# A block with windowed pooling and gated linear recurrence branches

A Trainium2 kernel in Tile, and a series of changes to it. Each change is traced through the code, then its result is given.

The kernel works through 2048 tokens in two passes of 1024, each pass in halves of 512 columns. Weight items are loaded by `SP` into `wr` tiles, split into high and low F32R parts in `whl` tiles, and handed out in a fixed order by `take`; each product is three matmuls into PSUM, and most projections use seven block products in place of eight. Per head, `quad` runs the projections while `tick` advances the `hgrn` generators, and `htick` also runs `behind_heads` steps in which `row_factors` forms weight combinations and stores them in DRAM tiles kept in `scr`. Semaphores follow from tracked tile accesses, each tag shares a fixed number of slots in first-write order, and `gated` additionally sets the issue order of loads behind the last store.

## The inputs

The reference program's inputs, by name, type and shape:

~~~text
x: float32 [1, 2048, 1024]
c: float32 [1, 1024]
w_ada: float32 [1, 1024, 3072]
b_ada: float32 [1, 3072]
g_pre: float32 [1, 1024]
g_post: float32 [1, 1024]
w_in: float32 [1, 1024, 7168]
pool_w: float32 [1, 4, 128, 128]
pool_scale: float32 [1, 512]
lb_logits: float32 [1, 1024]
hgrn_norm_g: float32 [1, 128]
w_pool_o: float32 [1, 512, 1024]
w_hgrn_o: float32 [1, 1024, 1024]
w_out: float32 [1, 1024, 1024]
~~~

## The kernel

This version passes the check below. Parts that the changes do not touch are left out, as marked.

~~~python
from contextlib import ExitStack, nullcontext
import numpy as np
import concourse.bass as bass
import concourse.tile as tile
from concourse import mybir
from concourse._compat import with_exitstack
F32 = mybir.dt.float32
F32R = mybir.dt.float32r
BF16 = mybir.dt.bfloat16
U8 = mybir.dt.uint8
I32 = mybir.dt.int32
AF = mybir.ActivationFunctionType
ALU = mybir.AluOpType
AX = mybir.AxisListType
MUL, ADD, SUB, MAX, MIN = ALU.mult, ALU.add, ALU.subtract, ALU.max, ALU.min
P = 128
SEQ = 2048
D = 1024
T = 512
NT = T // P
NB = T // 32
NPASS = SEQ // 1024
KT = D // P
NH = 8
NG = 4
WINDOWS = (2, 4, 8, 16)
HALO = 16
EPS = 1e-6
O_PV, O_PG, O_Q, O_F, O_I, O_G, O_MP, O_MH = 0, 512, 1024, 2048, 3072, 4096, 5120, 6144
LOOK = 4
MASK_W = P + 2 * 64 + 5 * NT * 64
NU = 76
GAP = 5
FAST_V, FAST_Y = True, True
ORDER_IN = ("x0", "x1", "h0", "h1", "x2", "h2", "h3", "x3", "h4", "h5", "h6", "h7")
KINDS = (("m", "gp"), ("gp", "m"))
def _constants():
    s = np.arange(P)[:, None]
    t = np.arange(P)[None, :]
    def odd(h):
        return np.array([i for i in range(P) if (i // h) % 2 == 1])
    cols = []
    def add(full, idx, reps=NT):
        m = full[:, idx] if idx is not None else full
        cols.append(np.tile(m, (1, reps)))
    add(s == t, None, 1)
    add(s == t - 1, odd(1))
    for h in (2, 8):
        add((s // (2 * h) == t // (2 * h)) & (s % (2 * h) < h), odd(h))
        b = (s // (4 * h) == t // (4 * h))
        r = NT if h == 2 else 1
        add(b & (s % (4 * h) >= h) & (s % (4 * h) < 2 * h), odd(2 * h), r)
        add(b & (s % (4 * h) < h), odd(2 * h), r)
    mask = np.concatenate(cols, axis=1).astype(np.int32)
    cnt = np.ones((P, NG * HALO), np.float32)
    for g, w in enumerate(WINDOWS):
        for i in range(HALO):
            cnt[:, g * HALO + i] = 1.0 / min(i + 1, w)
    return {"ident": np.eye(P, dtype=np.float32), "mask": mask, "icnt": cnt}
@with_exitstack
def tile_block(ctx: ExitStack, tc: tile.TileContext, x, c, w_ada, b_ada, g_pre, g_post, w_in,
               pool_w, pool_scale, lb_logits, hgrn_norm_g, w_pool_o, w_hgrn_o, w_out,
               ident_d, mask_d, icnt_d, w_pv_t, x_t, out):
    nc = tc.nc
    V, A, G, PE, SP = nc.vector, nc.scalar, nc.gpsimd, nc.tensor, nc.sync
    x, out = x[0], out[0]
    w_ada, w_in = w_ada[0], w_in[0]
    w_pool_o, w_hgrn_o, w_out, pool_w = w_pool_o[0], w_hgrn_o[0], w_out[0], pool_w[0]
    cst = ctx.enter_context(tc.tile_pool(name="cst", bufs=1))
    wrp = ctx.enter_context(tc.tile_pool(name="wrp", bufs=7))
    wp = ctx.enter_context(tc.tile_pool(name="wp", bufs=LOOK))
    up = ctx.enter_context(tc.tile_pool(name="up", bufs=NU))
    vp = ctx.enter_context(tc.tile_pool(name="vp", bufs=2))
    qp = ctx.enter_context(tc.tile_pool(name="qp", bufs=5))
    sp = ctx.enter_context(tc.tile_pool(name="sp", bufs=4))
    dp = ctx.enter_context(tc.tile_pool(name="dp", bufs=1, space=bass.MemoryType.DRAM))
    pj = ctx.enter_context(tc.tile_pool(name="pj", bufs=4, space=bass.MemoryType.PSUM))
    ph = ctx.enter_context(tc.tile_pool(name="ph", bufs=1, space=bass.MemoryType.PSUM))
    px = ctx.enter_context(tc.tile_pool(name="px", bufs=2, space=bass.MemoryType.PSUM))
    def utile(name, dt=F32):
        return up.tile([P, T], dt, tag="u", name=name)
    def dram(name, shape):
        return dp.tile(shape, F32, name=name, tag=name)
    def after(ins):
        return tc.issue_after(ins.ins) if ins is not None else nullcontext()
    last = {"st": None}
    state = {"prep": 0, "use": 0, "pre": 0}
    outs = []
    def store(key, dst, src):
        last["st"] = SP.dma_start(dst, src)
    def gated(dst, src, key=None):
        with after(last["st"]):
            return SP.dma_start(dst, src)
    ident = cst.tile([P, P], F32, name="ident")
# ... lines 95 to 105 left out
    mask = cst.tile([P, MASK_W], U8, name="mask")
    icnt = cst.tile([P, NG * HALO], F32, name="icnt")
# ... lines 108 to 114 left out
    pst = px.tile([P, T], F32, tag="px", name="pst")
    PE.transpose(pst[:, 0:48], rows, ident[0:48, 0:48])
    vec = cst.tile([P, 48], F32, name="vec")
    V.tensor_copy(vec, pst[:, 0:48])
    def col(nm, i=None):
        a, b = idx[nm]
        return vec[:, a:b] if i is None else vec[:, a + i:a + i + 1]
    small = cst.tile([P, 64], F32, name="small")
# ... lines 123 to 133 left out
    V.tensor_tensor(cact, col("c"), csg, op=MUL)
    mh = cst.tile([P, 8], F32, name="mh")
    G.memset(mh, -0.5)
    ko = "(k p) n -> p k n"
    items = []
    made = {}
    scr = {}
    ready = []
    def split(src32, hi, lo, e=None):
        return A.copy(hi, src32), (e or V).tensor_tensor(lo, src32, hi.bitcast(F32), op=SUB)
    def raw_load(name, srcs):
        raw = wrp.tile([P, T], F32, tag="wr", name=f"wr{name}")
        SP.dma_start(raw if srcs[1] is None else raw.rearrange("p (k n) -> p k n", n=srcs[1]), srcs[0])
        return raw
    def item_tile(name):
        return wp.tile([P, 2 * T], F32R, tag="whl", name=f"whl{name}")
    def item_split(name, raw):
        w = item_tile(name)
        split(raw, w[:, 0:T], w[:, T:2 * T])
        return w
    def keep(key, w, again):
        if again:
            scr[key] = dram("scr_" + "_".join(map(str, key)), [P, 2 * T])
            store(key, scr[key], w.bitcast(F32))
    def again(key, name):
        w = item_tile(name)
        SP.dma_start(w.bitcast(F32), scr[key])
        return w
    def plain_item(key, src, n, keep_it):
        def make():
            name = f"{len(ready)}"
            if key in scr:
                return [again(key, name)]
            w = item_split(name, early.pop(key) if key in early else raw_load(name, (src, n)))
            keep(key, w, keep_it)
            return [w]
        items.append((1, make, None))
    def quad_items(key, oa, ob, keep_it):
        def make():
            base = len(ready)
            if (key, 0) in scr:
                return [lambda i=i: again((key, i), f"{base + i}") for i in range(7)]
            r = {}
            def ld(nm, o, half):
                s = w_in[:, o:o + P].rearrange("(i two p) n -> two p i n", p=P, two=2)[half]
                r[nm] = raw_load(f"{base}{nm}", (s, P))
            def one(i, nm):
                w = item_split(f"{base + i}", r[nm])
                keep((key, i), w, keep_it)
                return w
            def f0():
                if key in made:
                    r["11"], r["12"] = made.pop(key)
                else:
                    ld("11", oa, 0)
                ld("21", ob, 0)
                ld("22", ob, 1)
                if "12" not in r:
                    ld("12", oa, 1)
                return one(0, "11")
            def f1():
                r["s1"] = wrp.tile([P, T], F32, tag="wr", name=f"wr{base}s1")
                V.tensor_tensor(r["s1"], r["21"], r["22"], op=ADD)
                return one(1, "s1")
            def f2():
                V.tensor_tensor(r["21"], r["11"], r["21"], op=SUB)
                V.tensor_tensor(r["11"], r["s1"], r["11"], op=SUB)
                return one(2, "11")
            def f3():
                w = one(3, "12")
                V.tensor_tensor(r["12"], r["12"], r["11"], op=SUB)
                return w
            return [f0, f1, f2, f3, lambda: one(4, "21"), lambda: one(5, "12"), lambda: one(6, "22")]
        items.append((7, make, None))
    def row_factors(key, src, e, whole=(), skip=()):
        steps = []
        for i in range(4):
            r = {}
            def ld(i=i, r=r):
                for nm, k, z in (("11", 0, 0), ("21", 0, 1), ("12", 1, 0), ("22", 1, 1)):
                    r[nm] = utile(f"ra{key}{i}{nm}")
                    SP.dma_start(r[nm], src[(2 * i + k) * P:(2 * i + k + 1) * P, z * T:(z + 1) * T])
            def put(f, nm, i=i, r=r):
                if f in whole:
                    scr[key, f, i] = dram(f"scr_{key}_{f}_{i}", [P, T])
                    store((key, f, i), scr[key, f, i], r[nm])
                    return
                w = [utile(f"rf{key}{f}{i}{z}", F32R) for z in range(2)]
                split(r[nm], w[0], w[1], e)
                scr[key, f, i] = dram(f"scr_{key}_{f}_{i}", [P, 2 * T])
                for z in range(2):
                    store((key, f, i), scr[key, f, i][:, z * T:(z + 1) * T], w[z].bitcast(F32))
            def sums(r=r, i=i):
                r["s1"] = utile(f"rs{key}{i}")
                tt(r["s1"], r["21"], r["22"], op=ADD, e=e)
            def sub(o, a, b, r=r):
                tt(r[o], r[a], r[b], op=SUB, e=e)
            nop = lambda: None
            todo = [(None, ld), (None, nop),
                    (0, lambda put=put: put(0, "11")),
                    (None, sums),
                    (1, lambda put=put: put(1, "12")),
                    (2, lambda put=put: put(2, "s1")),
                    (None, lambda sub=sub: sub("21", "11", "21")),
                    (None, lambda sub=sub: sub("11", "s1", "11")),
                    (3, lambda put=put: put(3, "11")),
                    (4, lambda put=put: put(4, "21")),
                    (None, lambda sub=sub: sub("12", "12", "11")),
                    (5, lambda put=put: put(5, "12")),
                    (6, lambda put=put: put(6, "22"))]
            steps += [g for f, g in todo if f not in skip]
        return steps
    early = {}
    pending = []
    def prep():
        if not pending:
            n, make, _ = items[state["prep"]]
            state["prep"] += 1
            while state["pre"] < min(state["prep"] + 2, len(items)):
                pre = items[state["pre"]][2]
                state["pre"] += 1
                if pre:
                    pre()
            if n == 1:
                ready.append(make()[0])
                return
            pending.extend(make())
        ready.append(pending.pop(0)())
    def more():
        return pending or state["prep"] < len(items)
    def take(look=LOOK):
        i = state["use"]
        if outs and i - outs[0][0] > 3:
            store("out", *outs.pop(0)[1:])
        state["use"] = i + 1
        while len(ready) < i + look and more():
            prep()
        w = ready[i]
        ready[i] = None
        return w if isinstance(w, tuple) else (w[:, 0:T], w[:, T:2 * T])
    def mm(o, l, r, start, stop):
        return PE.matmul(o, lhsT=l, rhs=r, start=start, stop=stop, skip_group_check=True)
    def three(ps, w, rhs, start, stop):
        hi, lo = w
        n = len(rhs)
        for k in range(n):
            wh, wl = hi[:, k * P:(k + 1) * P], lo[:, k * P:(k + 1) * P]
            rh, rl = rhs[k]
            mm(ps, wh, rh, start and k == 0, False)
            mm(ps, wh, rl, False, False)
            mm(ps, wl, rh, False, stop and k == n - 1)
    def bank(name):
        return pj.tile([P, T], F32, tag="pj", name=name)
    psa = [ph.tile([P, T], F32, tag=f"ph{i}", name=f"psa{i}") for i in range(2)]
    def side(name, i):
        if i < 2:
            return ph.tile([P, T], F32, tag=f"ph{i}", name=name)
        return px.tile([P, T], F32, tag="px", name=name)
    shv = cst.tile([P, 8], F32, name="shv")
    scv = cst.tile([P, 8], F32, name="scv")
# ... lines 294 to 302 left out
    cz = cst.tile([P, KT, 32], F32, name="cz")
# ... lines 304 to 324 left out
    pwt = cst.tile([P, NG * P], F32, name="pwt")
    def poolw_setup():
        SP.dma_start(pwt.rearrange("p (g d) -> p g d", d=P), pool_w.rearrange("g c d -> c g d"))
# ... lines 328 to 332 left out
    def pv_merge(g, wt):
        out = []
        for half in range(2):
            ps = px.tile([P, T], F32, tag="px", name=f"pvm{g}_{half}")
            for i in range(4):
                k = 2 * i + half
                mm(ps[:, i * P:(i + 1) * P], wt[k // 4][:, (k % 4) * P:(k % 4 + 1) * P],
                   pwt[:, g * P:(g + 1) * P], True, True)
            raw = wrp.tile([P, T], F32, tag="wr", name=f"wrpv{g}_{half}")
            A.copy(raw, ps)
            out.append(raw)
        made["gp", 2 * g] = out
# ... lines 345 to 358 left out
    def gate_out(n, acc, bg, gp):
        ones = utile(f"ones{n}")[:, 0:P]
        G.memset(ones, 1.0)
        pg = px.tile([P, T], F32, tag="px", name=f"pgate{n}")
# ... lines 363 to 366 left out
    S = [cst.tile([P, P], F32, name=f"S{h}") for h in range(NH)]
    for h in range(NH):
        G.memset(S[h], 0.0)
    PT = [cst.tile([P, NT, P], F32, name=f"PT{i}") for i in range(2)]
    for i in range(2):
        G.memset(PT[i], 0.0)
    halo = cst.tile([P, NG, HALO], F32, name="halo")
    G.memset(halo, 0.0)
    rst = cst.tile([P, SEQ // P], F32, name="rst")
    def v2(ap, n):
        return ap.rearrange("p (a b) -> p a b", b=n)
    def bc(ap, n):
        return ap.unsqueeze(2).broadcast_to([P, ap.shape[1], n])
    def tt(o, a, b, op=MUL, e=None):
        return (e or V).tensor_tensor(o, a, b, op=op)
    def xsq(tok, xs):
        s2 = sp.tile([P, 2], F32, tag="xss", name=f"xss{tok}")
        for n in range(2):
            jx = sp.tile([P, T], BF16, tag="jx", name=f"jx{tok}_{n}", bufs=1)
# ... lines 386 to 395 left out
    def x_first(cx, xss):
# ... lines 397 to 402 left out
        pts += [px.tile([P, T], F32, tag="px", name=f"xT{k}") for k in (4, 5)] + [psa[0]]
# ... lines 404 to 411 left out
    def x_turn(xss, k, tk, pt_):
        PE.transpose(pt_[:, tk * P:(tk + 1) * P], xss[tk][k // 4][:, (k % 4) * P:(k % 4 + 1) * P], ident)
# ... lines 414 to 416 left out
    def x_last(cx, xss):
        pt_ = px.tile([P, T], F32, tag="px", name="xT7")
# ... lines 419 to 421 left out
    one128 = cst.tile([P, P], F32, name="one128")
    G.memset(one128, 1.0)
    def r_row(p, t, cx):
        pr = px.tile([P, T], F32, tag="px", name=f"pr{p}_{t}")
        dg = utile(f"dg{p}_{t}")
        for tk in range(NT):
            tok = p * 8 + t * NT + tk
            sl = slice(tk * P, (tk + 1) * P)
            V.tensor_scalar(dg[:, sl], ident, rst[:, tok:tok + 1], None, op0=MUL)
            mm(pr[:, sl], one128, dg[:, sl], True, True)
        r = utile(f"rr{p}_{t}")
        A.copy(r, pr)
        cx["rr"][t] = r
    def xt_load(p, t, k, cx, load):
        xt = utile(f"h32_{p}_{t}_{k}")
        load(xt, x_t[k * P:(k + 1) * P, (2 * p + t) * T:(2 * p + t + 1) * T])
        cx["h32"][t, k] = xt
    def x_stats(tok):
        xsq(tok, x_rows(tok, gated))
    def x_cols(p, t, i, cx):
        cs = []
        for half in range(2):
            xc = utile(f"xc{p}_{t}_{i}_{half}")
            v = xc.rearrange("p (a n) -> p a n", n=256)
            tok = p * 8 + t * NT + half * 2
            gated(v, x[tok * P:(tok + 2) * P, i * 256:(i + 1) * 256].rearrange("(a p) n -> p a n", p=P))
            for a in range(2):
                V.tensor_scalar(v[:, a, :], v[:, a, :], rst[:, tok + a:tok + a + 1], None, op0=MUL)
            cs.append(v)
        cx["xc"][t, i] = cs
    def h_scale(t, k, cx):
        src = cx["h32"][t, k]
        tt(src, src, cx["rr"][t])
        A.activation(src, src, AF.Identity, bias=shv[:, k:k + 1], scale=scv[:, k:k + 1])
    def h_in(p, t, k, cx):
        if (t, k) in cx["h32"]:
            src = cx["h32"][t, k]
            if t in cx["rr"]:
                tt(src, src, cx["rr"][t])
        else:
            src = px.tile([P, T], F32, tag="px", name=f"xT{p}_{t}_{k}")
            for tk in range(NT):
                xs = cx["xc"][t, k // 2][tk // 2][:, tk % 2, (k % 2) * P:(k % 2 + 1) * P]
                PE.transpose(src[:, tk * P:(tk + 1) * P], xs, ident)
            cx["h32"][t, k] = utile(f"h32_{p}_{t}_{k}")
        h32 = cx["h32"][t, k]
        A.activation(h32, src, AF.Identity, bias=shv[:, k:k + 1], scale=scv[:, k:k + 1])
        nm = ("B11", "B21", "B12", "B22")[2 * t + k % 2]
        return part(p, nm, k // 2, h32, cx)
    def part(p, nm, i, src, cx):
        hi, lo = utile(f"h{nm}{p}_{i}", F32R), utile(f"l{nm}{p}_{i}", F32R)
        cx["mv"][nm, i] = (hi, lo)
        return split(src, hi, lo)
    def h_mix(p, i, cx):
        b11, b21, b12, b22 = (cx["h32"].pop(z) for z in ((0, 2 * i), (0, 2 * i + 1), (1, 2 * i), (1, 2 * i + 1)))
        t1 = utile(f"t1_{p}_{i}")
        tt(t1, b12, b11, op=SUB)
        tt(b12, b22, b12, op=SUB)
        tt(b22, b22, t1, op=SUB)
        tt(b21, b21, b22, op=SUB)
        part(p, "T2", i, b22, cx)
        part(p, "T1", i, t1, cx)
        part(p, "T3", i, b12, cx)
        part(p, "T4", i, b21, cx)
    def quad(name, cx, got, tick):
        mv = cx["mv"]
        def prod(ps, nm, start):
            three(ps, take(), [mv[nm, i] for i in range(4)], start, True)
# ... lines 490 to 518 left out
    def f_got(p, h, t, u, cx):
        F = utile(f"F{p}_{h}_{t}") if t == 0 else u
# ... lines 521 to 527 left out
    def hgrn(p, h, t, cx):
        n = f"{p}_{h}_{t}"
        F, Q = cx["F"].pop((h, t)), cx["Q"].pop((h, t))
        A.activation(F, F, AF.Identity, bias=lb[:, h:h + 1], scale=oml[:, h:h + 1])
        V.tensor_scalar(F, F, 1e-30, None, op0=MAX)
        QR = qp.tile([P, NB, 48], F32, tag="qr", name="QR" + n)
        A.copy(QR[:, :, 0:32], Q.rearrange("p (c t) -> p c t", t=32))
        K = utile("K" + n)
# ... lines 536 to 538 left out
        TT = utile("TT" + n)
# ... lines 540 to 562 left out
        moff = [0]
        def put(dst, src):
            w = src.shape[2]
            if len(dst.shape) == 3:
                m = mask[:, moff[0]:moff[0] + 4 * w].rearrange("p (a b) -> p a b", b=w)
                moff[0] += 4 * w
                shp = [P, NT, 4, w]
                V.copy_predicated(dst.rearrange("p (c a) b -> p c a b", c=NT), m.unsqueeze(1).broadcast_to(shp),
                                  src.unsqueeze(2).broadcast_to(shp))
                return
            a, b = dst.shape[2:]
            m = mask[:, moff[0]:moff[0] + NB * w].rearrange("p (c q a b) -> p c q a b", c=NT, q=4, b=b)
            moff[0] += NB * w
            V.copy_predicated(dst.rearrange("p (c q) a b -> p c q a b", c=NT), m,
                              src.rearrange("p c (a b) -> p c a b", b=b).unsqueeze(2)
                              .broadcast_to([P, NT, 4, a, b]))
        def blk(ap, b, hh):
            r = ap.rearrange("p (b a w) -> p b a w", b=b, w=2 * hh)[:, :, :, hh:2 * hh]
            return r[:, :, 0, :] if T // b == 2 * hh else r
        def sub(X, i, w, hh):
            r = X[:, :, i * w:(i + 1) * w]
            return r if hh == w else r.rearrange("p b (a w) -> p b a w", w=hh)
# ... lines 585 to 594 left out
        def build(hh, b, w):
            X = qp.tile([P, b, 3 * w], F32, tag="qr", name=f"X{hh}_{n}")
# ... lines 597 to 612 left out
        X = build(2, NB, 16)
        for _ in range(GAP):
            yield
        for hh in (2, 8):
# ... lines 617 to 622 left out
            if hh == 2:
                X = build(8, NB, 16)
            else:
                X = qp.tile([P, T], F32, tag="qr", name=f"X32_{n}")
# ... lines 627 to 650 left out
        pk = px.tile([P, T], F32, tag="px", name="pk" + n)
        for cc in range(NT):
            PE.transpose(pk[:, cc * P:(cc + 1) * P], K[:, cc * P:(cc + 1) * P], ident)
        KS = utile("KS" + n)
# ... lines 655 to 657 left out
        pd = px.tile([P, NT, P], F32, tag="px", name="pd" + n)
        for cc in range(NT):
            mm(pd[:, cc, :], KS[:, cc * P:(cc + 1) * P], vv(cc), True, True)
        SC = utile("SC" + n)
# ... lines 662 to 668 left out
        po = px.tile([P, NT, P], F32, tag="px", name="po" + n)
# ... lines 670 to 673 left out
        ss = sp.tile([P, NT], F32, tag="ss", name="ss" + n)
        for cc in range(NT):
            junk = sp.tile([P, T], BF16, tag="jx", name=f"junk{cc}_{n}", bufs=1)
# ... lines 677 to 686 left out
        pot = px.tile([P, T], F32, tag="px", name="pot" + n)
# ... lines 688 to 693 left out
    def pv_got(p, g, t, u, cx):
        n = f"{p}_{g}_{t}"
        w = WINDOWS[g]
        PV = qp.tile([P, HALO + T], F32, tag="qr", name="PV" + n)
# ... lines 698 to 702 left out
        while sh < w:
            nx = qp.tile([P, HALO + T], F32, tag="qr", name=f"W{sh}_{n}")
# ... lines 705 to 715 left out
    def pg_got(p, g, t, u, cx):
# ... lines 717 to 719 left out
        tt(sg, u, sg)
        V.scalar_tensor_tensor(sg, cx["pw"].pop((g, t)), col("psc", g), sg, op0=MUL, op1=MUL)
        two_out("P", p, g, t, sg, cx, g == NG - 1)
    def g_got(p, h, t, u, cx):
# ... lines 724 to 727 left out
    def m_got(p, j, row, t, u, cx):
        s = utile(f"sgm{p}_{j}_{row}") if t == 0 else u
        A.activation(s, u, AF.Sigmoid)
        store(("Sd", j, row), cx["Sd"][j, row][:, t, :], s)
    def v_job(p, t, grp, q, cx, hook=None):
        if q == 0:
            cx["psV"] = [bank(f"psV{p}_{t}_{grp}_{tk}") for tk in range(NT)]
        pss = cx["psV"]
        it = None
        def mul(k, w, tk):
            hh, hl = cx["mv"][("B11", "B21", "B12", "B22")[2 * t + k % 2], k // 2]
            xh, xl = hh[:, tk * P:(tk + 1) * P], hl[:, tk * P:(tk + 1) * P]
            mm(pss[tk], xh, w[0], k == 0, False)
            mm(pss[tk], xh, w[1], False, False)
            return mm(pss[tk], xl, w[0], False, k == KT - 1)
        if q < 3:
            for k2 in range(2):
                w = take(2 if p == 0 and t == 0 and grp == 0 else LOOK)
                with after(it):
                    for tk in range(NT):
                        im = mul(2 * q + k2, w, tk)
                if hook is not None:
                    it = hook(2 * q + k2, im)
            return
        ws = [take(), take(LOOK - 1)]
        for tk in range(NT):
            for k2 in range(2):
                mul(2 * q + k2, ws[k2], tk)
            vt = utile(f"V{p}_{t}_{grp}_{tk}")
            A.copy(vt, pss[tk])
            store("Vd", cx["Vd"][:, t * NT + tk, grp * T:(grp + 1) * T], vt)
    def v_head(p, h, cx):
        vt = vp.tile([P, 8, P], F32, tag="v", name=f"V{p}_{h}")
        gated(vt, cx["Vd"][:, :, h * P:(h + 1) * P], "Vd")
        cx["V"][h] = vt
    def rows7(name, mv, got, step, whole=(), swap=False):
        acc = [bank(f"ra{name}{tk}") for tk in range(NT)]
        c, s, u = [], [], []
        def fresh(to, z):
            to.append(utile(f"r{z}{name}{len(to)}"))
            return to[-1]
        def done(nm, tk, ps):
            if nm == "B11":
                A.copy(fresh(c, "c"), ps)
            elif nm == "B21":
                tt(c[tk], ps, c[tk], op=ADD)
                got(0, 0, tk, c[tk])
            elif nm == "T1":
                A.copy(fresh(s, "s"), ps)
            elif nm == "T2":
                tt(fresh(u, "u"), ps, s[tk], op=ADD)
            elif nm == "T3":
                tt(s[tk], ps, s[tk], op=ADD)
                got(1, 1, tk, s[tk])
            elif nm == "B22":
                tt(u[tk], ps, u[tk], op=ADD)
                got(0, 1, tk, u[tk])
            else:
                got(1, 0, tk, ps)
        for nm in ("B11", "B21", "T1", "T2", "T3", "B22", "T4"):
            ps = acc
            if nm in ("B21", "T1", "B22"):
                ps = [side(f"rx{name}{nm}{tk}", tk) for tk in range(NT)]
            def mul(i, w, tk):
                first = i == 0 and nm in ("B11", "B21", "T1", "B22")
                if swap:
                    wh, wl = (z[:, tk * P:(tk + 1) * P] for z in w)
                    xh, xl = mv[nm, i]
                    mm(ps[tk], wh, xh, first, False)
                    mm(ps[tk], wh, xl, False, False)
                    return mm(ps[tk], wl, xh, False, i == 3)
                xh, xl = (z[:, tk * P:(tk + 1) * P] for z in mv[nm, i])
                mm(ps[tk], xh, w[0], first, False)
                mm(ps[tk], xh, w[1], False, False)
                return mm(ps[tk], xl, w[0], False, i == 3)
            if nm in whole:
                ws = [take(whole[nm] - i) for i in range(4)]
                for tk in range(NT):
                    with after(it):
                        for i in range(4):
                            it = mul(i, ws[i], tk)
                    done(nm, tk, ps[tk])
                continue
            for i in range(2):
                w = take()
                for tk in range(NT):
                    mul(i, w, tk)
                step(nm, i)
            ws = [take(LOOK + 2 * (nm == "T3" and bool(whole))), take(LOOK - 1 + 2 * (nm == "T3" and bool(whole)))]
            for tk in range(NT):
                for i in (2, 3):
                    it = mul(i, ws[i - 2], tk)
                done(nm, tk, ps[tk])
            step(nm, 2)
# ... lines 822 to 867 left out
    def b_job(p, j, cx):
# ... lines 869 to 874 left out
        for t in range(2):
# ... lines 876 to 881 left out
            elif j % 2 == 1:
                forms("m", j // 2, cx["m32"])
    def forms(name, i, src):
        z4 = ((0, 2 * i), (0, 2 * i + 1), (1, 2 * i), (1, 2 * i + 1))
        b11, b21, b12, b22 = (src.pop(z) for z in z4)
        t1, t2 = utile(f"{name}t1_{i}"), utile(f"{name}t2_{i}")
        tt(t1, b12, b11, op=SUB)
        tt(b12, b22, b12, op=SUB)
        tt(t2, b22, t1, op=SUB)
        tt(b21, b21, t2, op=SUB)
        src.update({("T1", i): t1, ("T2", i): t2, ("T3", i): b12, ("B22", i): b22, ("T4", i): b21})
    NEXT = {"B11": "T1", "B21": "T2", "T1": "T3", "T2": "B22", "T3": "T4"}
    def next_parts(p, nm, i, tag, src, cx):
        if nm in NEXT:
            for k in ((0,), (1,), (2, 3))[i]:
                part(p, NEXT[nm] + tag, k, src.pop((NEXT[nm], k)), cx)
# ... lines 898 to 902 left out
    def g_half(p, h, cx):
        part(p, ("B11", "B21")[h % 2] + "g", h // 2, cx["g32"][0, h], cx)
# ... lines 905 to 910 left out
        def got(n, t, jj, src):
            j = 4 * n + jj
            a, s = cx["a"].pop((j, t)), sm.pop((n, t, jj))
            tt(s, src, s)
            tt(a, a, s, op=ADD)
            cx["m32"][t, j] = a
            if t == 0:
                part(p, ("B11", "B21")[j % 2] + "m", j // 2, a, cx)
            i = j // 2
            if all((z, k) in cx["m32"] for z in range(2) for k in (2 * i, 2 * i + 1)):
                if n == 0:
                    forms("m", i, cx["m32"])
                else:
                    after_all.append(i)
# ... lines 925 to 933 left out
    def gg_in(p, cx):
        cx["gg"] = []
        for n in range(2):
            g = utile(f"gg{p}_{n}")
            gated(g, ggd[n], "gg")
            cx["gg"].append(g)
    def y_fast(p, cx, more_steps):
        fin = p == NPASS - 1
        rs = [[sp.tile([P, 2], F32, tag="ys7", name=f"ys7_{p}_{t}_{tk}", bufs=8) for tk in range(NT)] for t in range(2)]
        ys, xr = {}, {}
        def x_in(t, tk):
            tok = p * 8 + t * NT + tk
            for n in range(2):
                xr[t, tk, n] = utile(f"xr{p}_{t}_{tk}_{n}")
                gated(xr[t, tk, n], x[tok * P:(tok + 1) * P, n * T:(n + 1) * T])
        behind = []
        def got(n, t, tk, src):
            if (n, t) == (0, 1):
                x_in(0, tk)
            jy = sp.tile([P, T], BF16, tag="jx", name=f"jy{p}_{t}_{n}_{tk}", bufs=1)
            A.activation(jy, src, AF.Square, scale=1.0 / 32, accum_out=rs[t][tk][:, n:n + 1])
            y = src if n == t else utile(f"y{p}_{t}_{n}_{tk}")
            iy = tt(y, src, cx["gg"][n])
            ys[t, tk, n] = y
            if n != 1 - t:
                return
            r = rs[t][tk][:, 0:1]
            G.tensor_scalar(r, r, rs[t][tk][:, 1:2], EPS, op0=ADD, op1=ADD)
            tt(r, r, mh[:, 0:1], op=ALU.pow, e=G)
            def scale():
                tok = p * 8 + t * NT + tk
                for n2 in range(2):
                    y, xx = ys.pop((t, tk, n2)), xr[t, tk, n2]
                    V.scalar_tensor_tensor(xx, y, r, xx, op0=MUL, op1=ADD)
                    o = (out[tok * P:(tok + 1) * P, n2 * T:(n2 + 1) * T], xx)
                    if t == 1 or not fin:
                        outs.append((state["use"], *o))
                    else:
                        while outs:
                            store("out", *outs.pop(0)[1:])
                        SP.dma_start(*o)
            with after(iy):
                while behind:
                    behind.pop()()
            behind.append(scale)
        def step(nm, i):
            next_parts(p, nm, i, "m", cx["m32"], cx)
            if nm == ("T2" if fin else "T3"):
                for tk in ((0,), (1,), (2, 3))[i]:
                    x_in(1, tk)
            if fin and (nm, i) == ("T1", 0):
                hold_last()
            more_steps(nm, i)
        rows7(f"y{p}", Tagged(cx["mv"], "m"), got, step, {"B22": 2 * LOOK, "T4": LOOK} if fin else ())
        behind.pop()()
    cxs = []
    for p in range(NPASS):
        cx = {k: {} for k in ("sm", "F", "Q", "G", "V", "pw", "Gd", "Pd", "Sd", "gP", "gG", "a", "mg", "xc", "rr", "h32", "m32", "g32",
                              "mv", "y", "yss")}
        cx["Vd"] = dram(f"Vd{p}", [P, 8, D])
        for h in range(NH):
            cx["Gd"][h] = dram(f"Gd{p}_{h}", [P, 2, T])
        for g in range(NG):
            cx["Pd"][g] = dram(f"Pd{p}_{g}", [P, 2, T])
        for j in range(KT):
            for w in range(2):
                cx["Sd"][j, w] = dram(f"Sd{p}_{j}_{w}", [P, 2, T])
        cxs.append(cx)
    def krow(src, k, o):
        return src[k * P:(k + 1) * P, o:o + T]
    held = {}
    def hold_last():
        n = 0
        for f in (5, 6):
            for i in (2, 3):
                w = []
                for z in range(2):
                    if n < 7:
                        w.append(wrp.tile([P, T], F32R, tag="wr", name=f"wl{f}{i}{z}"))
                    else:
                        w.append(utile(f"wl{f}{i}{z}", F32R))
                    SP.dma_start(w[z].bitcast(F32), scr["y7", f, i][:, z * T:(z + 1) * T])
                    n += 1
                held["y7", f, i] = tuple(w)
    def whole_item(src):
        r = []
        n = len(items)
        items.append((1, lambda: [item_split(f"{len(ready)}", r.pop())], lambda: r.append(raw_load(f"i{n}", (src(), None)))))
    FORMED = {"v7": (w_in[:, O_I:O_I + D], (0, 1, 6), (2, 3, 4, 5)), "y7": (w_out, (0, 1), ()), "b7": (w_hgrn_o, (), ())}
    def factor_items(key, fin=True):
        src, plain, whole = FORMED[key]
        for f in range(7):
            for i in range(4):
                z = (key, f, i)
                if key == "y7" and fin and f > 4 and i > 1:
                    items.append((1, lambda z=z: [held.pop(z)], None))
                elif f in plain:
                    k, c = {0: (0, 0), 1: (1, 0), 6: (1, 1)}[f]
                    whole_item(lambda i=i, k=k, c=c: krow(src, 2 * i + k, c * T))
                elif f in whole:
                    whole_item(lambda z=z: scr[z])
                else:
                    items.append((1, lambda z=z: [again(z, f"{len(ready)}")], None))
    for p in range(NPASS):
        if p > 0 and FAST_V:
            factor_items("v7")
        for t in range(0 if p > 0 and FAST_V else 2):
            for grp in range(2):
                for k in range(KT):
                    plain_item(("v", grp, k), krow(w_in, k, O_I + grp * T), None, t == 1 and not FAST_V)
        for h in range(NH):
            quad_items(("fq", h), O_F + h * P, O_Q + h * P, p == 0)
            for kind in KINDS[h == NH - 1]:
                if kind == "m":
                    quad_items(("m", h), O_MP + h * P, O_MH + h * P, p == 0)
                else:
                    quad_items(("gp", h), (O_PV if h % 2 == 0 else O_PG) + (h // 2) * P, O_G + h * P, p == 0)
        for j in range(KT):
            plain_item(("a", j), w_pool_o[:, j * P:(j + 1) * P].rearrange(ko, p=P), P, p == 0)
        for j in range(KT if p < NPASS - 1 else 0):
            for half in range(2):
                plain_item(("b", j, half),
                           w_hgrn_o[half * T:(half + 1) * T, j * P:(j + 1) * P].rearrange(ko, p=P), P, False)
        if p == NPASS - 1:
            factor_items("b7")
        factor_items("y7", p == NPASS - 1)
    active = []
    def tick():
        for g in list(active):
            try:
                next(g)
            except StopIteration:
                active.remove(g)
    def once(steps):
        if steps:
            steps.pop(0)()
    parts = {}
    xss = [x_rows(tk, SP.dma_start) for tk in range(NT)]
# ... lines 1072 to 1106 left out
    for p in range(NPASS):
        cx = cxs[p]
        mixes = [lambda p=p, i=i, cx=cx: h_mix(p, i, cx) for i in range(4)]
        if p == 0:
# ... lines 1111 to 1126 left out
            poolw_setup()
            late = [lambda k=k: h_in(0, 1, k, cxs[0]) for k in range(KT)]
        if p > 0 and FAST_V:
            def v_got(n, t, tk, src):
                vt = src
                if (n, t) == (1, 0):
                    vt = utile(f"V{p}_{t}_{n}_{tk}")
                    A.copy(vt, src)
                store("Vd", cx["Vd"][:, t * NT + tk, n * T:(n + 1) * T], vt)
            def v_step(nm, i):
                if nm == "B11":
                    for k in ((0,), (1,), (2, 3))[i]:
                        forms("x", k, cx["h32"])
                next_parts(p, nm, i, "", cx["h32"], cx)
            rows7(f"V{p}", cx["mv"], v_got, v_step)
        vj = [] if p > 0 and FAST_V else [(t, grp, q) for t in range(2) for grp in range(2) for q in range(4)]
        if p == 0:
            vj = vj[4:]
        for n, (t, grp, q) in enumerate(vj):
            if (t, grp, q) == (1, 0, 0):
                while late:
                    once(late)
            v_job(p, t, grp, q, cx)
            if t == 0:
                for _ in range(3 if p == 0 else 1):
                    once(late)
            elif q != 2:
                once(mixes)
        while mixes and p == 0:
            once(mixes)
        psa[:] = [ph.tile([P, T], F32, tag=f"ph{i}", name=f"psa{p}_{i}") for i in range(2)]
        behind_heads = []
        for key in (("y7", "v7"), ("b7",))[p]:
            src, plain, whole = FORMED[key]
            behind_heads += row_factors(key, src, V, whole, plain)
        every = [0]
        def htick():
            tick()
            every[0] += 1
            if every[0] % 5 in (1, 3):
                once(behind_heads)
        for h in range(NH):
            if 0 < h < NH - 1:
                v_head(p, h + 1, cx)
            n = f"{p}_{h}"
            def fq(row, t, u):
                (f_got, q_got)[row](p, h, t, u, cx)
            def gp(row, t, u):
                if row == 1:
                    g_got(p, h, t, u, cx)
                elif h % 2 == 1:
                    pg_got(p, h // 2, t, u, cx)
                else:
                    pv_got(p, h // 2, t, u, cx)
            wt = pv_load(h // 2) if p == 0 and h % 2 == 0 else None
            steps = []
            def tick_in():
                htick()
                once(steps)
            quad("fq" + n, cx, fq, htick)
            if h == 0:
                for z in range(2):
                    v_head(p, z, cx)
            active.extend(hgrn(p, h, t, cx) for t in range(2))
            if wt:
                pv_merge(h // 2, wt)
            htick()
            for i, kind in enumerate(KINDS[h == NH - 1]):
                if kind == "gp":
                    quad("gp" + n, cx, gp, htick)
                else:
                    if h == NH - 1:
                        steps += [lambda: None]
                        steps += [lambda g=g: two_in("P", p, g, cx) for g in range(NG - 1)]
                        steps += [lambda g=g: two_split("P", g, cx) for g in range(NG - 1)]
                    quad("m" + n, cx, lambda row, t, u: m_got(p, h, row, t, u, cx), tick_in)
                htick()
            while steps:
                once(steps)
            if p + 1 < NPASS:
                x_stats(8 + h)
        while behind_heads:
            once(behind_heads)
        for j in range(KT):
            if j > 0:
                two_in("G", p, j - 1, cx)
            if j > 1 and p < NPASS - 1:
                two_split("G", j - 2, cx)
            elif j > 1:
                g_half(p, j - 2, cx)
                if j % 2 == 1:
                    forms("g", j // 2 - 1, cx["g32"])
            a_job(p, j, cx)
        if p < NPASS - 1:
            two_split("G", NH - 2, cx)
        else:
            g_half(p, NH - 2, cx)
        while active:
            tick()
        if p == NPASS - 1:
            g_half(p, NH - 1, cx)
            b_fast(p, cx, [lambda: forms("g", 3, cx["g32"])])
        sums = []
        for j in range(KT if p < NPASS - 1 else 0):
            if p == 0 and j in (0, 3):
                sums.append(gate_sum(j // 3))
            b_job(p, j, cx)
            if p == 0 and j in (2, 5):
                gate_out(*sums.pop())
        gg_in(p, cx)
        late = []
        if p + 1 < NPASS:
            nx = cxs[p + 1]
            early = [lambda t=t: r_row(1, t, nx) for t in range(2)]
            tks = [(t, k) for t in range(2) for k in range(KT)]
            def one(i):
                if i < 16:
                    xt_load(1, *tks[i], nx, gated)
                if 1 < i < 18:
                    h_scale(*tks[i - 2], nx)
                if 2 < i < 3 + KT:
                    k = i - 3
                    part(1, ("B11", "B21")[k % 2], k // 2, nx["h32"][0, k], nx)
            early += [lambda i=i: one(i) for i in range(18)]
            def y_step(nm, i):
                once(early)
            y_fast(p, cx, y_step)
            while early:
                once(early)
        else:
            y_fast(p, cx, lambda nm, i: None)
    assert all(w is None for w in ready) and not more()
_INS = ["x", "c", "w_ada", "b_ada", "g_pre", "g_post", "w_in", "pool_w", "pool_scale", "lb_logits",
        "hgrn_norm_g", "w_pool_o", "w_hgrn_o", "w_out"]
def kernel(**inputs):
    import concourse.bacc as _bacc
    from concourse.bass_utils import run_bass_kernel_spmd as _run
    nc = _bacc.Bacc("TRN2", target_bir_lowering=False, num_devices=1, dynamic_dma_scratch_size=1024)
    arrays, args = {}, []
    feed = {k: np.ascontiguousarray(inputs[k]) for k in _INS}
    feed.update(_constants())
    feed["w_pv_t"] = np.ascontiguousarray(feed["w_in"][0, :, O_PV:O_PV + NG * P].T)
    feed["x_t"] = np.ascontiguousarray(feed["x"][0].T)
    for name, a in feed.items():
        arrays[f"in_{name}_dram"] = a
        args.append(nc.dram_tensor(f"in_{name}_dram", a.shape, mybir.dt.from_np(a.dtype), kind="ExternalInput").ap())
    args.append(nc.dram_tensor("out_0_dram", (1, SEQ, D), F32, kind="ExternalOutput").ap())
# ... lines 1274 to 1278 left out
~~~

## The check

Each version is built for the chip and then run in the instruction-level simulator with its race detector on. The run must end, and the outputs must be finite and agree with the reference within bounds. A version can fail by a data race (a PSUM bank conflict among them), a semaphore race, a deadlock, NaN or inf, wrong values, a read of memory that it has not written, or a refusal by the build. The simulator fills memory that was never written with NaN and refuses most reads of bytes that still belong to an earlier tile. Tile gives a tile its slot at its first write; tiles of one tag take their slots in the order in which the code first writes them, while other ready work may be reordered; a deadlock over slots is found when the kernel is built.

## Change 1, to the kernel above

~~~diff
--- before.py
+++ after.py
@@ -229,6 +229,14 @@
             def sub(o, a, b, r=r):
                 tt(r[o], r[a], r[b], op=SUB, e=e)
             nop = lambda: None
+            def both(f, g):
+                return lambda: (f(), g())
+            if whole:
+                steps += [ld, nop, both(sums, lambda put=put: put(2, "s1")),
+                          lambda sub=sub: sub("21", "11", "21"),
+                          both(lambda sub=sub: sub("11", "s1", "11"), lambda put=put: (put(4, "21"), put(3, "11"))),
+                          both(lambda sub=sub: sub("12", "12", "11"), lambda put=put: put(5, "12"))]
+                continue
             todo = [(None, ld), (None, nop),
                     (0, lambda put=put: put(0, "11")),
                     (None, sums),
@@ -728,7 +736,7 @@
     def m_got(p, j, row, t, u, cx):
         s = utile(f"sgm{p}_{j}_{row}") if t == 0 else u
         A.activation(s, u, AF.Sigmoid)
-        store(("Sd", j, row), cx["Sd"][j, row][:, t, :], s)
+        last["st"] = A.dma_start(cx["Sd"][j, row][:, t, :], s)
     def v_job(p, t, grp, q, cx, hook=None):
         if q == 0:
             cx["psV"] = [bank(f"psV{p}_{t}_{grp}_{tk}") for tk in range(NT)]
~~~

The change groups the `row_factors` steps of a key with `whole` factors into six per `i`, and issues the `Sd` store in `m_got` from `A` instead of `SP`. Two things are to be checked: whether each factor is complete in `r` when its `put` stores it, despite the in-place `sub` calls, and whether `gated` loads stay correctly ordered when `last["st"]` is an `A` instruction.

For `v7`, `whole` is `(2, 3, 4, 5)`, so the new branch runs; `y7` and `b7` have `()` and keep their steps. Per `i`, `sums` writes `r["s1"]` and `put(2, "s1")` stores it; nothing writes it again. `sub("21", "11", "21")` reads `11` before `sub("11", "s1", "11")` overwrites it, and only then do `put(4, "21")` and `put(3, "11")` run. `sub("12", "12", "11")` merely reads `11`, and `put(5, "12")` follows. Each factor is final at its store, and a group still uses five `u` tiles, over six calls instead of ten.

`tc.issue_after` adds a NoSync edge only to instructions on the given instruction's engine. With `last["st"]` on `A`, the `SP` load in `gated` gets none. The Trainium skill's page "DMA: Bandwidth & Descriptors" states that a shared queue does not order a dependent DMA; the completion semaphore does. That edge sets issue order alone, so no load's data could rest on it: `v_head` reads `cx["Vd"]`, a pool tile with tracked stores, and `x_in` and `xt_load` read `x` and `x_t`, which nothing writes. A dropped edge adds no wait.

Verdict: it passes the check.

Result: the version passed the check.

## Change 2, to the kernel above

This one passes the check and is taken as given; a later change starts from it.

~~~diff
--- before.py
+++ after.py
@@ -229,7 +229,7 @@
             def sub(o, a, b, r=r):
                 tt(r[o], r[a], r[b], op=SUB, e=e)
             nop = lambda: None
-            todo = [(None, ld), (None, nop),
+            todo = [(None, ld), (None, nop), (None, nop),
                     (0, lambda put=put: put(0, "11")),
                     (None, sums),
                     (1, lambda put=put: put(1, "12")),
@@ -262,9 +262,9 @@
     def more():
         return pending or state["prep"] < len(items)
     def take(look=LOOK):
+        if outs:
+            store("out", *outs.pop(0))
         i = state["use"]
-        if outs and i - outs[0][0] > 3:
-            store("out", *outs.pop(0)[1:])
         state["use"] = i + 1
         while len(ready) < i + look and more():
             prep()
@@ -449,10 +449,6 @@
                 V.tensor_scalar(v[:, a, :], v[:, a, :], rst[:, tok + a:tok + a + 1], None, op0=MUL)
             cs.append(v)
         cx["xc"][t, i] = cs
-    def h_scale(t, k, cx):
-        src = cx["h32"][t, k]
-        tt(src, src, cx["rr"][t])
-        A.activation(src, src, AF.Identity, bias=shv[:, k:k + 1], scale=scv[:, k:k + 1])
     def h_in(p, t, k, cx):
         if (t, k) in cx["h32"]:
             src = cx["h32"][t, k]
@@ -467,6 +463,8 @@
         h32 = cx["h32"][t, k]
         A.activation(h32, src, AF.Identity, bias=shv[:, k:k + 1], scale=scv[:, k:k + 1])
         nm = ("B11", "B21", "B12", "B22")[2 * t + k % 2]
+        if p > 0 and nm == "B12":
+            return None
         return part(p, nm, k // 2, h32, cx)
     def part(p, nm, i, src, cx):
         hi, lo = utile(f"h{nm}{p}_{i}", F32R), utile(f"l{nm}{p}_{i}", F32R)
@@ -967,10 +965,10 @@
                     V.scalar_tensor_tensor(xx, y, r, xx, op0=MUL, op1=ADD)
                     o = (out[tok * P:(tok + 1) * P, n2 * T:(n2 + 1) * T], xx)
                     if t == 1 or not fin:
-                        outs.append((state["use"], *o))
+                        outs.append(o)
                     else:
                         while outs:
-                            store("out", *outs.pop(0)[1:])
+                            store("out", *outs.pop(0))
                         SP.dma_start(*o)
             with after(iy):
                 while behind:
@@ -1135,9 +1133,11 @@
                 store("Vd", cx["Vd"][:, t * NT + tk, n * T:(n + 1) * T], vt)
             def v_step(nm, i):
                 if nm == "B11":
-                    for k in ((0,), (1,), (2, 3))[i]:
-                        forms("x", k, cx["h32"])
-                next_parts(p, nm, i, "", cx["h32"], cx)
+                    for _ in range(len(late) if i == 2 else 2):
+                        once(late)
+                elif nm == "B21":
+                    for _ in range(2 if i == 2 else 1):
+                        once(mixes)
             rows7(f"V{p}", cx["mv"], v_got, v_step)
         vj = [] if p > 0 and FAST_V else [(t, grp, q) for t in range(2) for grp in range(2) for q in range(4)]
         if p == 0:
@@ -1152,7 +1152,7 @@
                     once(late)
             elif q != 2:
                 once(mixes)
-        while mixes and p == 0:
+        while mixes:
             once(mixes)
         psa[:] = [ph.tile([P, T], F32, tag=f"ph{i}", name=f"psa{p}_{i}") for i in range(2)]
         behind_heads = []
@@ -1163,10 +1163,11 @@
         def htick():
             tick()
             every[0] += 1
-            if every[0] % 5 in (1, 3):
+            if every[0] % 2 == 1:
                 once(behind_heads)
+        v_head(p, 0, cx)
         for h in range(NH):
-            if 0 < h < NH - 1:
+            if h + 1 < NH:
                 v_head(p, h + 1, cx)
             n = f"{p}_{h}"
             def fq(row, t, u):
@@ -1184,9 +1185,6 @@
                 htick()
                 once(steps)
             quad("fq" + n, cx, fq, htick)
-            if h == 0:
-                for z in range(2):
-                    v_head(p, z, cx)
             active.extend(hgrn(p, h, t, cx) for t in range(2))
             if wt:
                 pv_merge(h // 2, wt)
@@ -1238,18 +1236,19 @@
         if p + 1 < NPASS:
             nx = cxs[p + 1]
             early = [lambda t=t: r_row(1, t, nx) for t in range(2)]
-            tks = [(t, k) for t in range(2) for k in range(KT)]
-            def one(i):
-                if i < 16:
-                    xt_load(1, *tks[i], nx, gated)
-                if 1 < i < 18:
-                    h_scale(*tks[i - 2], nx)
-                if 2 < i < 3 + KT:
-                    k = i - 3
-                    part(1, ("B11", "B21")[k % 2], k // 2, nx["h32"][0, k], nx)
-            early += [lambda i=i: one(i) for i in range(18)]
+            for t, steps in ((0, early), (1, late)):
+                for k in range(KT + 2):
+                    def one(t=t, k=k):
+                        if k < KT:
+                            xt_load(1, t, k, nx, gated)
+                        if k > 1:
+                            h_in(1, t, k - 2, nx)
+                    steps.append(one)
             def y_step(nm, i):
-                once(early)
+                if early:
+                    once(early)
+                elif nm == "T4":
+                    once(late)
             y_fast(p, cx, y_step)
             while early:
                 once(early)
~~~

## Change 3, on top of change 1

~~~diff
--- before.py
+++ after.py
@@ -60,7 +60,7 @@
 @with_exitstack
 def tile_block(ctx: ExitStack, tc: tile.TileContext, x, c, w_ada, b_ada, g_pre, g_post, w_in,
                pool_w, pool_scale, lb_logits, hgrn_norm_g, w_pool_o, w_hgrn_o, w_out,
-               ident_d, mask_d, icnt_d, w_pv_t, x_t, out):
+               ident_d, mask_d, icnt_d, w_pv_t, x_t, w_quad, w_po, w_ho, out):
     nc = tc.nc
     V, A, G, PE, SP = nc.vector, nc.scalar, nc.gpsimd, nc.tensor, nc.sync
     x, out = x[0], out[0]
@@ -134,7 +134,6 @@
     V.tensor_tensor(cact, col("c"), csg, op=MUL)
     mh = cst.tile([P, 8], F32, name="mh")
     G.memset(mh, -0.5)
-    ko = "(k p) n -> p k n"
     items = []
     made = {}
     scr = {}
@@ -175,8 +174,7 @@
                 return [lambda i=i: again((key, i), f"{base + i}") for i in range(7)]
             r = {}
             def ld(nm, o, half):
-                s = w_in[:, o:o + P].rearrange("(i two p) n -> two p i n", p=P, two=2)[half]
-                r[nm] = raw_load(f"{base}{nm}", (s, P))
+                r[nm] = raw_load(f"{base}{nm}", (w_quad[o // P, half], None))
             def one(i, nm):
                 w = item_split(f"{base + i}", r[nm])
                 keep((key, i), w, keep_it)
@@ -205,6 +203,11 @@
                 return w
             return [f0, f1, f2, f3, lambda: one(4, "21"), lambda: one(5, "12"), lambda: one(6, "22")]
         items.append((7, make, None))
+    due = []
+    def factor_step(steps):
+        while due:
+            store("due", *due.pop(0))
+        once(steps)
     def row_factors(key, src, e, whole=(), skip=()):
         steps = []
         for i in range(4):
@@ -216,13 +219,13 @@
             def put(f, nm, i=i, r=r):
                 if f in whole:
                     scr[key, f, i] = dram(f"scr_{key}_{f}_{i}", [P, T])
-                    store((key, f, i), scr[key, f, i], r[nm])
+                    due.append((scr[key, f, i], r[nm]))
                     return
                 w = [utile(f"rf{key}{f}{i}{z}", F32R) for z in range(2)]
                 split(r[nm], w[0], w[1], e)
                 scr[key, f, i] = dram(f"scr_{key}_{f}_{i}", [P, 2 * T])
                 for z in range(2):
-                    store((key, f, i), scr[key, f, i][:, z * T:(z + 1) * T], w[z].bitcast(F32))
+                    due.append((scr[key, f, i][:, z * T:(z + 1) * T], w[z].bitcast(F32)))
             def sums(r=r, i=i):
                 r["s1"] = utile(f"rs{key}{i}")
                 tt(r["s1"], r["21"], r["22"], op=ADD, e=e)
@@ -956,7 +959,7 @@
                 gated(xr[t, tk, n], x[tok * P:(tok + 1) * P, n * T:(n + 1) * T])
         behind = []
         def got(n, t, tk, src):
-            if (n, t) == (0, 1):
+            if fin and (n, t) == (0, 1):
                 x_in(0, tk)
             jy = sp.tile([P, T], BF16, tag="jx", name=f"jy{p}_{t}_{n}_{tk}", bufs=1)
             A.activation(jy, src, AF.Square, scale=1.0 / 32, accum_out=rs[t][tk][:, n:n + 1])
@@ -989,6 +992,9 @@
             if nm == ("T2" if fin else "T3"):
                 for tk in ((0,), (1,), (2, 3))[i]:
                     x_in(1, tk)
+            if nm == "T4" and not fin and i < 2:
+                for tk in (2 * i, 2 * i + 1):
+                    x_in(0, tk)
             if fin and (nm, i) == ("T1", 0):
                 hold_last()
             more_steps(nm, i)
@@ -1057,11 +1063,13 @@
                 else:
                     quad_items(("gp", h), (O_PV if h % 2 == 0 else O_PG) + (h // 2) * P, O_G + h * P, p == 0)
         for j in range(KT):
-            plain_item(("a", j), w_pool_o[:, j * P:(j + 1) * P].rearrange(ko, p=P), P, p == 0)
+            if p == 0:
+                plain_item(("a", j), w_po[j], None, False)
+            else:
+                whole_item(lambda j=j: w_po[j])
         for j in range(KT if p < NPASS - 1 else 0):
             for half in range(2):
-                plain_item(("b", j, half),
-                           w_hgrn_o[half * T:(half + 1) * T, j * P:(j + 1) * P].rearrange(ko, p=P), P, False)
+                plain_item(("b", j, half), w_ho[j, half], None, False)
         if p == NPASS - 1:
             factor_items("b7")
         factor_items("y7", p == NPASS - 1)
@@ -1246,18 +1254,31 @@
         if p + 1 < NPASS:
             nx = cxs[p + 1]
             early = [lambda t=t: r_row(1, t, nx) for t in range(2)]
-            tks = [(t, k) for t in range(2) for k in range(KT)]
-            def one(i):
-                if i < 16:
-                    xt_load(1, *tks[i], nx, gated)
-                if 1 < i < 18:
-                    h_scale(*tks[i - 2], nx)
-                if 2 < i < 3 + KT:
-                    k = i - 3
-                    part(1, ("B11", "B21")[k % 2], k // 2, nx["h32"][0, k], nx)
-            early += [lambda i=i: one(i) for i in range(18)]
+            def x_half(k):
+                part(1, ("B11", "B21")[k % 2], k // 2, nx["h32"][0, k], nx)
+            def load4(n):
+                for k in range(4 * n, 4 * n + 4):
+                    xt_load(1, 0, k, nx, gated)
+            def one(k):
+                if k < KT:
+                    h_scale(0, k, nx)
+                if k > 0:
+                    x_half(k - 1)
+            early[0:2] = [lambda f=f, n=n: (load4(n), f()) for n, f in enumerate(early)]
+            early += [lambda k=k: one(k) for k in range(KT + 1)]
+            def load2(n):
+                for k in (2 * n, 2 * n + 1):
+                    xt_load(1, 1, k, nx, gated)
             def y_step(nm, i):
                 once(early)
+                if nm == "B22":
+                    load2(i)
+                if nm == "T4":
+                    if i == 0:
+                        load2(3)
+                    else:
+                        for k in range(4 * i - 4, 4 * i):
+                            h_scale(1, k, nx)
             y_fast(p, cx, y_step)
             while early:
                 once(early)
@@ -1275,6 +1296,11 @@
     feed.update(_constants())
     feed["w_pv_t"] = np.ascontiguousarray(feed["w_in"][0, :, O_PV:O_PV + NG * P].T)
     feed["x_t"] = np.ascontiguousarray(feed["x"][0].T)
+    feed["w_quad"] = np.ascontiguousarray(
+        feed["w_in"][0].reshape(4, 2, P, -1, P).transpose(3, 1, 2, 0, 4)).reshape(-1, 2, P, T)
+    feed["w_po"] = np.ascontiguousarray(feed["w_pool_o"][0].reshape(4, P, KT, P).transpose(2, 1, 0, 3)).reshape(KT, P, T)
+    feed["w_ho"] = np.ascontiguousarray(
+        feed["w_hgrn_o"][0].reshape(2, 4, P, KT, P).transpose(3, 0, 2, 1, 4)).reshape(KT, 2, P, T)
     for name, a in feed.items():
         arrays[f"in_{name}_dram"] = a
         args.append(nc.dram_tensor(f"in_{name}_dram", a.shape, mybir.dt.from_np(a.dtype), kind="ExternalInput").ap())
~~~

The change pre-arranges weights on the host as `w_quad`, `w_po` and `w_ho`, queues `row_factors` stores in `due`, and retimes the loads around `y_fast`. Two things are to be checked: whether the host layouts equal the slices that the replaced loads read, and whether every entry of `due` is stored before its `scr` buffer is read.

`w_quad` reshapes `w_in` to (i, two, p, block, n) and transposes to (block, two, p, i, n). `w_quad[o // P, half]` therefore holds at `[p, i * 128 + n]` what the slice with `"(i two p) n -> two p i n"` gave; every `o` is a multiple of 128. `w_po[j]` and `w_ho[j, half]` are ordered (p, k, n), exactly the removed `ko`. The layouts equal the replaced slices.

`put` now appends every store to `due`. In pass 0 `y7` adds factors 2 to 6, four `i` each, two halves: 40 entries; `v7` adds 16. Only `factor_step` empties `due`, and nothing calls it: `htick` and the loop `while behind_heads:` both run `once(behind_heads)`. The `scr` tiles that `put` creates are never written.

In pass 0 `factor_items("y7", p == NPASS - 1)` takes `f` = 0 and 1 from `w_out`. Its next item is `again` on `("y7", 2, 0)`, which loads all 128 × 1024 elements of that unwritten tile: NaN. The unwritten `v7` buffers are met later, since their items follow in pass 1.

Verdict: it produces NaN or inf.

Result: the version produced NaN or inf.

~~~text
NonfiniteError: scr_y7_2_0_1601 has 131072 nan elements, 100%
~~~

## Change 4, on top of change 2

~~~diff
--- before.py
+++ after.py
@@ -979,9 +979,9 @@
             if nm == ("T2" if fin else "T3"):
                 for tk in ((0,), (1,), (2, 3))[i]:
                     x_in(1, tk)
-            if fin and (nm, i) == ("T1", 0):
-                hold_last()
             more_steps(nm, i)
+        if fin:
+            hold_last()
         rows7(f"y{p}", Tagged(cx["mv"], "m"), got, step, {"B22": 2 * LOOK, "T4": LOOK} if fin else ())
         behind.pop()()
     cxs = []
~~~

The change moves the last pass's `hold_last` call from the `T1` step of `y_fast` to just before `rows7`. Two things are to be checked: whether every raw load that still needs a `wr` slot after `hold_last` can get one before the held tiles are consumed, and whether the held tile taken from `up` leaves enough `u` slots through `rows7`.

`hold_last` writes eight tiles, the two halves of factors 5 and 6 for `i` = 2 and 3; the first seven take tag `wr`, which has `bufs=7`. The y7 items of `f` = 0 and 1 need eight raw loads from the same tag. With `rows7`'s closing `take(LOOK)` and `take(LOOK - 1)`, the b7 items leave two y7 items in `ready`, and `prep` starts raw loads two further: the four of `f` = 0. The raw load of `f` = 1, `i` = 0 is therefore first written after the seven held tiles and waits for one of them.

The held tiles are freed by the `B22` and `T4` matmuls. The `B22` ones accumulate onto the product of `f` = 5, `i` = 0, whose `whl` tile comes in tag order after that of `f` = 1, `i` = 0. That earlier tile is split from the waiting raw load. `T4`'s own `whl` tiles stand further behind. The circle is closed with 7 of 7 slots held.

The eighth held tile takes one of `NU` = 76 `u` slots and has no part in this circle.

Verdict: it deadlocks.

Result: the version deadlocked.

~~~text
DeadlockException: Deadlock detected!
Tile wri200_17638 (needed by I-17639, InstDMACopy from kernel.py::146) is waiting for a slot of tag 'wr' of pool 'wrp' (bufs=7); all of that tag's slots are held by wl520_17618, wl521_17620, wl530_17622, wl531_17624, wl620_17626, wl621_17628, wl630_17630.
If the tiles on a line above must be live at the same time, raise bufs= for their tag or give some of them another tag.
  line 1273, in kernel: with tile.TileContext(nc) as tc:
~~~
